# A change to a kernel

A Trainium2 kernel in Tile. Each change is traced through the code before it is run; then its result is given, and at the end why.

## The inputs

From the reference program:

~~~python
D_MODEL = 1024
BATCH = 1
SEQ = 1024
DEPTH = 2
HEAD_DIM = 64
ATTN_HEADS = 8
ATTN_KV_HEADS = 2
ATTN_GROUP = ATTN_HEADS // ATTN_KV_HEADS
WINDOW = 128
ATTN_BLOCK = 128
ROPE_THETA = 10000.0
RET_HEADS = 4
RET_DK = 64
RET_DV = 64
RET_CHUNK = 128
GLA_HEADS = 4
GLA_DK = 32
GLA_DV = 64
GLA_CHUNK = 64
GLA_GATE_RANK = 16
GLA_GATE_NORMALIZER = 16.0
EPS = 1e-6
ATTN_W = ATTN_HEADS * HEAD_DIM
RET_W = RET_HEADS * RET_DV
GLA_W = GLA_HEADS * GLA_DV
D_MIX = ATTN_W + RET_W + GLA_W
IN_SIZES = (
    ATTN_HEADS * HEAD_DIM, ATTN_KV_HEADS * HEAD_DIM, ATTN_KV_HEADS * HEAD_DIM, ATTN_W,
    RET_HEADS * RET_DK, RET_HEADS * RET_DK, RET_HEADS * RET_DV, RET_W,
    GLA_HEADS * GLA_DK, GLA_HEADS * GLA_DK, GLA_HEADS * GLA_DV, GLA_W,
    GLA_GATE_RANK,
)
D_IN = sum(IN_SIZES)
IN_SPLITS = [int(s) for s in np.cumsum(IN_SIZES)[:-1]]
kernel_name = "hymba_style_swa_retention_gla_hybrid"
_drawn_inputs = setup_inputs
def setup_inputs(seed: int = 0) -> dict:
    key = jax.random.key(seed)
    ks = jax.random.split(key, 16)
    f32 = jnp.float32
    x = jax.random.normal(ks[0], (BATCH, SEQ, D_MODEL), f32)
    c = jax.random.normal(ks[1], (BATCH, D_MODEL), f32)
    positions = jnp.broadcast_to(jnp.arange(SEQ, dtype=jnp.int32)[None, :], (BATCH, SEQ))
    w_mod = jax.random.normal(ks[2], (DEPTH, D_MODEL, 3 * D_MODEL), f32) * (0.5 * D_MODEL ** -0.5)
    b_mod = jax.random.normal(ks[3], (DEPTH, 3 * D_MODEL), f32) * 0.01
    pre_norm_gain = 1.0 + 0.02 * jax.random.normal(ks[4], (DEPTH, D_MODEL), f32)
    post_norm_gain = 1.0 + 0.02 * jax.random.normal(ks[5], (DEPTH, D_MODEL), f32)
    w_in = jax.random.normal(ks[6], (DEPTH, D_MODEL, D_IN), f32) * (D_MODEL ** -0.5)
    attn_sinks = 0.5 * jax.random.normal(ks[7], (DEPTH, ATTN_HEADS), f32)
    gla_gate_w = jax.random.normal(ks[8], (DEPTH, GLA_GATE_RANK, GLA_HEADS * GLA_DK), f32) * (GLA_GATE_RANK ** -0.5)
    gla_gate_b = 0.01 * jax.random.normal(ks[9], (DEPTH, GLA_HEADS * GLA_DK), f32)
    gla_norm_gain = 1.0 + 0.02 * jax.random.normal(ks[10], (DEPTH, GLA_DV), f32)
    w_out = jax.random.normal(ks[11], (DEPTH, D_MIX, D_MODEL), f32) * (D_MIX ** -0.5)
    return {"x": x, "c": c, "positions": positions, "w_mod": w_mod, "b_mod": b_mod,
            "pre_norm_gain": pre_norm_gain, "post_norm_gain": post_norm_gain, "w_in": w_in,
            "attn_sinks": attn_sinks, "gla_gate_w": gla_gate_w, "gla_gate_b": gla_gate_b,
            "gla_norm_gain": gla_norm_gain, "w_out": w_out}
def setup_inputs(seed=0):
    import zlib
    import numpy as np
    out = dict(_drawn_inputs(seed))
    spreads = {}
    factors = {'b_mod': 2.88,
     'pre_norm_gain': 3.588,
     'post_norm_gain': 6.445,
     'attn_sinks': 22.73,
     'gla_gate_b': 8.0,
     'gla_norm_gain': 8.0}
    for name, (base, spread) in spreads.items():
        noise = np.random.default_rng([zlib.crc32(name.encode()), seed]).standard_normal(out[name].shape)
        drawn = base * np.exp(spread * noise) if base else spread * noise
        out[name] = __import__('jax').numpy.asarray(drawn.astype(out[name].dtype))
    for name, factor in factors.items():
        out[name] = (out[name] * factor).astype(out[name].dtype)
    return out
~~~

## The kernel

This version passes the check below. Parts that the changes do not touch are left out, as marked.

~~~python
import math
from contextlib import ExitStack
import numpy as np
import concourse.bass as bass
import concourse.tile as tile
from concourse import bass_utils, mybir
from concourse._compat import with_exitstack
F32 = mybir.dt.float32
F32R = mybir.dt.float32r
I32 = mybir.dt.int32
AF = mybir.ActivationFunctionType
ALU = mybir.AluOpType
AX = mybir.AxisListType
P = 128
D = 1024
S = 1024
DEPTH = 2
NT = S // P
NP_ = NT // 2
KT = D // P
EPS = 1e-6
# ... lines 22 to 39 left out
PLACES = {0: (0, 0, 272), 1: (0, WIDE, 256), 2: (0, WIDE + SLOT, 272)}
PLACES.update({3 + i: (1, i * SLOT, 256) for i in range(4)})
PLAIN = 2
SW = dict(W00=6, T1=3, W11=4, W10=5, T2=2, T3=0, T4=1)
# ... lines 44 to 46 left out
    PLACE.append(dict(gg=_w, rg=5, rq=6, rk=_w, rv=5, gqk=6, gv=_w, kv=5, aq0=6, aq1=_w, ag0=5, ag1=_w,
                      o0=_t[0], o1=_t[1], o2=5, o3=6))
LOG_CLAMP = -24.0
def host_constants():
# ... lines 51 to 56 left out
    freq = np.concatenate([rope, ret]).astype(f)
# ... lines 58 to 78 left out
def trunk(ctx: ExitStack, tc: tile.TileContext, ins, cst, out):
    nc = tc.nc
    V, A, G, T = nc.vector, nc.scalar, nc.gpsimd, nc.tensor
    x_in, c_in, pos_in, w_mod, b_mod, pre_g, post_g, w_in, sinks, gw_in, gb_in, gn_in, w_out, w_ga, w_last, w_m0 = [
        ins[n] for n in _INS
    ]
    cp = ctx.enter_context(tc.tile_pool(name="const", bufs=1))
    bp = ctx.enter_context(tc.tile_pool(name="big", bufs=1))
    gp = ctx.enter_context(tc.tile_pool(name="work", bufs=2))
    ps = ctx.enter_context(tc.tile_pool(name="psum", bufs=3, space=bass.MemoryType.PSUM))
    dr = ctx.enter_context(tc.tile_pool(name="dram", bufs=1, space=bass.MemoryType.DRAM))
    uid = [0]
    def nm(s):
        uid[0] += 1
        return f"{s}_{uid[0]}"
    def mod_stage():
        return gp.tile([P, 512], F32, tag="sm8", name=nm("ms"), bufs=BMOD)
    def t2(dt=F32):
        return gp.tile([P, 512], dt, tag="t2", name=nm("t2"), bufs=B2)
    def t1(dt=F32):
        return gp.tile([P, 256], dt, tag="t1", name=nm("t1"), bufs=B1)
    def stage():
        return gp.tile([P, 512], F32, tag="st", name=nm("st"), bufs=BST)
    def small(w, dt=F32):
        return gp.tile([P, w], dt, tag="sm", name=nm("sm"), bufs=BS)
    def scores(name):
        t = gp.tile([P, 528], F32, tag="smx", name=nm(name), bufs=SMB)
        return t[:, 0:516].rearrange("p (h q) -> p h q", h=4)
    def mm():
        return ps.tile([P, 512], F32, tag="mm", name=nm("mm"), bufs=MMB)
    def aux(dt=F32):
        return ps.tile([P, 512], dt, tag="aux", name=nm("aux"), bufs=8 - MMB)
    def f(ap):
        return ap.bitcast(F32)
    arenas = [bp.tile([P, 2 * WIDE + SLOT], F32R, name="arena0")]
    def place(i):
        n, o, w = PLACES[i]
        return arenas[n][:, o:o + 2 * KT * w].rearrange("p (a k n) -> p a k n", a=2, k=KT)
    def both(x, y):
        return bass.AP(x.tensor, x.offset, [x.ap[0], (y.offset - x.offset, 2), (1, 256)])
    def eng(k):
        return G if EN[k] == "G" else V
    def copy(k, dst, src):
        if EN[k] == "A":
            A.activation(dst, src, AF.Copy)
# ... lines 124 to 132 left out
    def mult(dst, lhsT, rhs, start, stop, cost=None):
# ... lines 134 to 146 left out
    def transp(dst, src, idn):
        T.transpose(dst, src, idn)
        clk[0] += 0.056 if src.dtype == F32R else 0.109
    def lat(key, l):
        return L[key + "@1"] if l and key + "@1" in L else L[key]
    def job(gen):
        jobs.append([clk[0], None, gen])
    def flag(name, lat=0.0):
        flags[name] = clk[0] + lat
# ... lines 156 to 180 left out
    def await_flag(name):
        while name not in flags or flags[name] > clk[0]:
            pump()
            if name in flags and flags[name] <= clk[0]:
                break
            rs = [r for r in map(ready, jobs) if r is not None]
            if name in flags:
                rs.append(flags[name])
            assert rs, name
            clk[0] = max(clk[0], min(rs))
    def cload(name, dt=F32, eng=nc.sync):
        a = cst[name]
        t = cp.tile(list(a.shape), dt, name="c_" + name)
        eng.dma_start(t, a)
        return t
# ... lines 196 to 206 stand in the diff
    V.memset(mhalf, -0.5)
    xs = dr.tile([NT, P, D], F32, name="xs")
    mixS = dr.tile([NT, P, 2, KT, P], F32, name="mixS")
    mixF = dr.tile([NT, P, KT, P], F32, name="mixF")
    aoS = dr.tile([NT, P, 4, P], F32, name="aoS")
    sgS = dr.tile([NT, P, 256], F32, name="sgS")
    srS = dr.tile([NT, P, 256], F32, name="srS")
    tabS = dr.tile([2, 2, 32, S], F32, name="tabS")
    tabA = dr.tile([4, 32, 2, S], F32, name="tabA")
    tab = cp.tile([P, 2, S], F32, name="tab")
    modc = {}
    modg = {}
    def mod_rows(l, j, eng=nc.sync):
        rows = t1()[0:16, 0:P]
        eng.dma_start(rows[0:8, :], b_mod[l:l + 1, j * D:(j + 1) * D].rearrange("o (k p) -> (o k) p", p=P))
        eng.dma_start(rows[8:16, :], pre_g[l:l + 1, :].rearrange("o (k p) -> (o k) p", p=P))
        return rows
    def mod_rows_t(rows, pool=aux):
        pr = pool()
        transp(pr[:, 0:16], rows, ident[0:16, 0:16])
        rc = small(16)
        V.tensor_copy(rc, pr[:, 0:16])
        return rc
    def mod_cols(l, j, hh, pm, rc):
        res = modc[(l, j)]
        ks = slice(4 * hh, 4 * hh + 4)
        if j == 0:
            V.tensor_tensor(res[:, ks], pm[:, 0:4], rc[:, ks], ALU.add)
        else:
            col = small(4)
            V.tensor_tensor(col, pm[:, 0:4], rc[:, ks], ALU.add)
            V.scalar_tensor_tensor(res[:, ks], col, 1.0, rc[:, 8 + 4 * hh:12 + 4 * hh], ALU.add, ALU.mult)
    def mod_tile(l, j):
        modc[(l, j)] = cp.tile([P, KT], F32, name=nm(f"mod{j}"), tag=f"mod{j}")
    def mod_third(l, j):
        if j < 2:
            mod_tile(l, j)
            rows = mod_rows(l, j)
            yield lat("mod1", l)
            rc = mod_rows_t(rows)
        else:
            res = cp.tile([P, D], F32, name=nm("modg"), tag="modg")
            modg[l] = res
        for hh in range(2):
            c0 = j * D + 512 * hh
            acc = gp.tile([P, 512], F32, tag="acc", name=nm("acc"), bufs=1)
            if j == 2:
                G.memset(acc, 0.0)
                nc.sync.dma_start(acc[0:1, :], b_mod[l:l + 1, c0:c0 + 512])
            for k in range(KT):
# ... lines 257 to 262 left out
                yield lat("mod2", l)
            yield lat("mod3", l)
            pm = aux()
            if j < 2:
                for b in range(4):
                    mult(pm[:, b:b + 1], acc[:, b * P:(b + 1) * P], ones[:, 0:1], True, True)
                mod_cols(l, j, hh, pm, rc)
                if j == 0:
                    flag(("modh", l, hh), lat("mod4", l))
            else:
                mult(pm, allones, acc, True, True)
                gain = mod_stage()
                nc.sync.dma_start(gain, post_g[l:l + 1, 512 * hh:512 * hh + 512].to_broadcast((P, 512)))
                V.tensor_tensor(res[:, 512 * hh:512 * hh + 512], pm, gain, ALU.mult)
            yield lat("mod5", l)
        flag(("mod", l, j), lat("mod6", l))
    def mod_all(l, js, after=None):
        if after is not None:
            yield (0.0, after)
        for j in js:
            yield from mod_third(l, j)
    sincos = cp.tile([P, NT, 2, 64], F32, name="sincos")
    TWO_PI = 2.0 * math.pi
    def cw_consts(scale):
        rest = TWO_PI
        cs = []
        for _ in range(4):
            e = math.floor(math.log2(abs(rest))) if rest else 0
            q = 2.0 ** (e - 10)
            v = math.floor(rest / q) * q
            cs.append(v)
            rest -= v
# ... lines 295 to 301 stand in the diff
        V.tensor_tensor(ang.rearrange("p (t k) -> p t k", t=NT), posf.unsqueeze(2).to_broadcast((P, NT, 64)),
                        freq.unsqueeze(1).to_broadcast((P, NT, 64)), ALU.mult)
        yield
        V.tensor_scalar(nn, ang, 1.0 / (TWO_PI * 4096.0), MAGIC, ALU.mult, ALU.add)
        yield
        V.tensor_scalar(nn, nn, MAGIC, None, ALU.subtract)
        yield
        for cv in cw_consts(4096.0):
            V.scalar_tensor_tensor(ang, nn, -cv, ang, ALU.mult, ALU.add)
            yield
        V.tensor_scalar(n2, ang, 1.0 / TWO_PI, MAGIC, ALU.mult, ALU.add)
        yield
        V.tensor_scalar(n2, n2, MAGIC, None, ALU.subtract)
        yield
        for i, cv in enumerate(cw_consts(1.0)):
            V.scalar_tensor_tensor(red, n2, -cv, red if i else ang, ALU.mult, ALU.add)
            yield
        V.tensor_scalar(red, red, PIF, -PIF, ALU.min, ALU.max)
        yield
        rv = red.rearrange("p (t k) -> p t k", t=NT)
        sn, cs = sincos[:, :, 0, :], sincos[:, :, 1, :]
        A.activation(cs, rv, AF.Sin, scale=0.5)
        A.activation(sn, rv, AF.Sin)
        yield
        V.scalar_tensor_tensor(cs, cs, -2.0, cs, ALU.mult, ALU.mult)
        yield
        V.tensor_scalar(cs, cs, 1.0, None, ALU.add)
    def tables_T():
        tbs = []
        for i in range(2):
            yield L["tt1"] if i == 0 else L["tt2"]
            pt = aux()
            for t in range(4):
                transp(pt[:, t * P:(t + 1) * P], sincos[:, 4 * i + t].rearrange("p s k -> p (s k)"), ident)
            tb = t2()
            A.activation(tb, pt, AF.Copy, scale=0.125)
            ts = slice(512 * i, 512 * i + 512)
            nc.sync.dma_start(tabS[:, :, :, ts].rearrange("s c k n -> (s c k) n"), tb)
            tbs.append(tb)
        yield L["tt3"]
        for b in range(4):
            nc.sync.dma_start(tab[32 * b:32 * b + 32], tabS[:, 1].rearrange("s k n -> k s n"))
        flag("tab", L["tt6"])
        for i in range(2):
            for h in range(4):
                yield L["tt4"]
                for j in range(2):
                    nc.sync.dma_start(tabA[h, :, j, 512 * i:512 * i + 512], tbs[i][64 * j:64 * j + 32])
    gnc = cp.tile([P, DEPTH], F32, name="gnc")
# ... lines 351 to 353 left out
    def convert():
        conv, st = flying.pop(0)
        conv(*st)
    def loader(l):
        while queue or flying:
            if queue:
                n, issue, conv = queue.pop(0)
                while flying and sum(len(s) for _, s in flying) + n > LAG + 1:
                    convert()
                flying.append((conv, issue()))
                yield lat("ld1", l)
            else:
                convert()
                yield lat("ld2", l)
        loading[0] = False
    loading = [False]
    def drain():
        while queue:
            n, issue, conv = queue.pop(0)
            while flying and sum(len(s) for _, s in flying) + n > LAG + 1:
                convert()
            flying.append((conv, issue()))
        while flying:
            convert()
    def request(l, n, issue, conv):
        queue.append((n, issue, conv))
        if not loading[0]:
            loading[0] = True
            job(loader(l))
# ... lines 383 to 385 left out
    class Paced:
        def __init__(self, issue, conv):
            self.parts, self.todo, self.out = (issue, conv), list(range(4)), []
        def issue(self):
            kc = self.todo.pop(0)
            self.out.append((kc, self.parts[0](kc)))
        def convert(self):
            kc, st = self.out.pop(0)
            self.parts[1](kc, *st)
    def load(l, name, first=None):
        if l >= DEPTH:
# ... lines 397 to 399 left out
        def issue(kc):
            st = stage().rearrange("p (k n) -> p k n", k=2)
            dma("lw", st, sv[:, 2 * kc:2 * kc + 2, :])
            return (st,)
        def conv(kc, st):
            wt = unit(l, name)
            hi, lo = (wt[:, a, 2 * kc:2 * kc + 2, 0:256] for a in range(2))
            if name[0] == "o" and kc == 3:
                A.activation(hi, st, AF.Copy, scale=gnc[:, l:l + 1])
                V.scalar_tensor_tensor(lo, st, gnc[:, l:l + 1], f(hi), ALU.mult, ALU.subtract)
            else:
                if first:
                    A.activation(hi, st, AF.Copy)
                else:
                    copy(f"whi{kc}", hi, st)
                e = G if first == "AG" or name[0] == "o" and kc == 2 else eng(f"wlo{kc}")
                e.tensor_tensor(lo, st, f(hi), ALU.subtract)
            if kc == 3:
                if name == "gg" and not first:
                    gt = wt[:, :, :, 256:272]
                    st = t1()
# ... lines 421 to 429 left out
    def sw(name):
        n, o, _ = PLACES[SW[name]]
# ... lines 432 to 436 left out
    def sw_split(name, k, st, key):
        w = sw(name)
        copy("sh" + key, w[:, 0, k], st)
        eng("sl" + key).tensor_tensor(w[:, 1, k], st, f(w[:, 0, k]), ALU.subtract)
    def sw_diff(dst, i, k, x, y):
        if i and k > 1:
            V.scalar_tensor_tensor(dst, x, gnc[:, DEPTH - 1:DEPTH], y, ALU.mult, ALU.subtract)
        else:
            eng("sd").tensor_tensor(dst, x, y, ALU.subtract)
    def sw_first(name):
        def conv(k, x, y=None):
            if y is not None:
                sw_diff(x, 0, k, x, y)
            if name[0] == "W" and name[1] == "1" and k > 1:
                w, g = sw(name), gnc[:, DEPTH - 1:DEPTH]
                A.activation(w[:, 0, k], x, AF.Copy, scale=g)
                V.scalar_tensor_tensor(w[:, 1, k], x, g, f(w[:, 0, k]), ALU.mult, ALU.subtract)
            else:
                sw_split(name, k, x, f"w{k}")
            if k == 3:
                flag(("sw", name))
        for k in range(4):
            if name == "T1":
                request(DEPTH - 1, 2, lambda k=k: (sw_load(k, 0, 1), sw_load(k, 0, 0)), lambda *s, k=k: conv(k, *s))
            else:
                i, j = int(name[1]), int(name[2])
                request(DEPTH - 1, 1, lambda k=k: (sw_load(k, i, j),), lambda *s, k=k: conv(k, *s))
    def sw_second():
        drain()
        for k in range(4):
# ... lines 467 to 469 left out
            eng("sd").tensor_tensor(s2, s3, s2, ALU.add)
            sw_split("T2", k, s2, "t2")
# ... lines 472 to 474 left out
            yield L["sw1"]
        for name in ("T2", "T3", "T4"):
            flag(("sw", name))
    PASSES = ((0, 0), (1, 0), (0, 1))
    def accum(dst, lhs_of, rhs_of, ks=range(KT)):
        q = 0
        for a, b in PASSES:
            for k in ks:
                mult(dst, lhs_of(a, k), rhs_of(b, k), q == 0 and ks[0] == 0, q == 3 * len(ks) - 1 and ks[-1] == KT - 1)
# ... lines 484 to 486 left out
    def project(dst, l, t, w, n=256, ks=range(KT)):
        if ks[-1] == KT - 1:
            await_flag(("hT", l, t))
        c = slice((t % 2) * P, (t % 2) * P + P)
        h = hT[(l, t // 2)]
        accum(dst, lambda a, k: h[:, a, k, c], lambda b, k: w[:, b, k, 0:n], ks)
    def project_T(pm, l, hf, w, c):
        h0, h1 = hT[(l, 2 * hf)], hT[(l, 2 * hf + 1)]
        accum(pm.rearrange("p (s n) -> p s n", s=2), lambda a, k: w[:, a, k, c:c + P],
              lambda b, k: both(h0[:, b, k, :], h1[:, b, k, :]))
    def project_P(pm, l, p, w, c):
        h = hT[(l, p)]
        accum(pm, lambda a, k: w[:, a, k, c:c + P], lambda b, k: h[:, b, k, 0:256])
    def rstd_of(ss, w, scale, eps):
        r = small(w)
        if isinstance(eps, float):
            V.tensor_scalar(r, ss, scale, eps, ALU.mult, ALU.add)
        else:
            V.scalar_tensor_tensor(r, ss, scale, eps, ALU.mult, ALU.add)
        G.tensor_tensor(r, r, mhalf[:, :w], ALU.pow)
        return r
    def rstd2(ss):
        sst = small(1)
        V.tensor_tensor(sst, ss[:, 0:1], ss[:, 1:2], ALU.add)
        return rstd_of(sst, 1, 1.0 / D, EPS)
    hT = {}
    def squares(xt, to):
        ss = small(2)
        for j in range(2):
            A.activation(to[j], xt[j], AF.Square, accum_out=ss[:, j:j + 1])
        return ss
    def pre(l, t, xt, xn=None):
        p, tt = divmod(t, 2)
        if tt == 0:
            hT[(l, p)] = place(TOK[l][p])
        h = hT[(l, p)]
        junk = [t2(), t2()]
        r = rstd2(squares(xt, junk))
        xn = xn or junk
        for j in range(2):
            if EN[f"xn{j}"] == "A":
                A.activation(xn[j], xt[j], AF.Copy, scale=r)
            else:
                V.tensor_scalar(xn[j], xt[j], r, None, ALU.mult)
        yield lat("pre1", l)
        for j in range(2):
            yield (0.0, ("modh", l, j))
            x = aux()
            at = [x[:, i * P:(i + 1) * P] for i in range(4)]
            for k in range(4):
                transp(at[k], xn[j][:, k * P:(k + 1) * P], ident)
            hf = t2()
            for k in range(4):
                kt = 4 * j + k
                ks = slice(k * P, (k + 1) * P)
                gain, shift = modc[(l, 1)][:, kt:kt + 1], modc[(l, 0)][:, kt:kt + 1]
                if EN[f"mod{j}"] == "A":
                    A.activation(hf[:, ks], at[k], AF.Identity, scale=gain, bias=shift)
                else:
                    V.tensor_scalar(hf[:, ks], at[k], gain, shift, ALU.mult, ALU.add)
            hv = hf.rearrange("p (k n) -> p k n", k=4)
            hi = h[:, 0, 4 * j:4 * j + 4, tt * P:(tt + 1) * P]
            lo = h[:, 1, 4 * j:4 * j + 4, tt * P:(tt + 1) * P]
            A.activation(hi, hv, AF.Copy)
            eng(f"hlo{j}").tensor_tensor(lo, hv, f(hi), ALU.subtract)
        flag(("hT", l, t), 3.0)
    def pre_first(t, xt):
        yield L["pf3"] + L["pf2"] * (t - 4)
        yield from pre(0, t, xt, xt)
    def mix_tile(dt=F32R):
        return gp.tile([P, 2, KT, P], dt, tag="mx", name=nm("mx"), bufs=2)
# ... lines 558 to 570 stand in the diff
        for t in range(4):
# ... lines 572 to 585 stand in the diff
        posr = gp.tile([8, P], F32, tag="t1", name="posr", bufs=B1)
        V.tensor_copy(posr, pos_i)
        pposf = aux()
        transp(pposf[:, 0:8], posr, ident[0:8, 0:8])
        V.tensor_copy(posf, pposf[:, 0:8])
        more(1)
        A.activation(th0, c_nat, AF.Tanh, scale=0.5)
# ... lines 593 to 612 stand in the diff
            hT[(0, p)] = place(TOK[0][p])
        def products(b, ts):
            for t in ts:
                h = hT[(0, t // 2)]
# ... lines 617 to 675 stand in the diff
    causal = cload("causal")
    mask2 = cload("mask2", I32)
    curmask = cload("curmask", I32)
    rmask = cload("rmask")
    hmask = cload("hmask")
# ... lines 681 to 689 stand in the diff
        gat.append(gp.tile([P, NT * P], F32R, tag="kT1", name=nm("gaT"), bufs=1)[:, 0:512])
        G.memset(f(gat[-1]), 1.0)
    stR = cp.tile([P, 2, P], F32, name="stR")
    stG = cp.tile([P, 4, 64], F32, name="stG")
    stC = cp.tile([P, 64], F32, name="stC")
    gz = {}
    def gla_tiles():
        for b in range(2):
            z_ = mix_tile(F32).rearrange("p a k q -> p (a k q)")
            G.memset(z_, 0.0)
            if b == 0:
                gz["kx"] = z_[:, 0:1024].rearrange("p (s c q) -> p s c q", s=4, c=2)
                gz["kd"] = z_[:, 1024:1792].rearrange("p (s q) -> p s q", s=3)
            else:
# ... lines 704 to 714 stand in the diff
    for l in range(DEPTH):
        c = slice(P * l, P * l + P)
        for r in (0, 16, 32):
            nc.sync.dma_start(gwf[r:r + 16, c], gw_in[l])
        nc.sync.dma_start(gwf[48:50, c], gb_in[l:l + 1, :].to_broadcast((2, P)))
    gwv = gwf.rearrange("p (l n) -> p l n", l=2)
    G.tensor_copy(gwt, gwv)
    G.tensor_tensor(gwt[32:49], gwv[32:49], f(gwt[32:49]), ALU.subtract)
    def rotary(dst, src, nh, t, kind):
        s4 = src.rearrange("p (h c k) -> p h c k", h=nh, c=2)
        sn = sincos[:, t, 0, kind * 32:kind * 32 + 32]
        cs = sincos[:, t, 1, kind * 32:kind * 32 + 32]
        b = gp.tile([P, 256], F32, tag="tr", name=nm("tr"), bufs=1)
        b4 = b[:, 0:nh * 64].rearrange("p (h c k) -> p h c k", h=nh, c=2)
        d4 = dst.rearrange("p (h c k) -> p h c k", h=nh, c=2)
        V.tensor_tensor(d4, s4, cs.unsqueeze(1).unsqueeze(1).to_broadcast((P, nh, 2, 32)), ALU.mult)
        snb = sn.unsqueeze(1).to_broadcast((P, nh, 32))
        V.tensor_tensor(b4[:, :, 0, :], s4[:, :, 1, :], snb, ALU.mult)
        V.tensor_tensor(b4[:, :, 1, :], s4[:, :, 0, :], snb, ALU.mult)
        V.tensor_tensor(d4[:, :, 0, :], d4[:, :, 0, :], b4[:, :, 0, :], ALU.subtract)
        V.tensor_tensor(d4[:, :, 1, :], d4[:, :, 1, :], b4[:, :, 1, :], ALU.add)
    def new_kv():
        kv.clear()
        kv["kT"] = [gp.tile([P, NT * P], F32R, tag=f"kT{a}", name=nm("kT"), bufs=1) for a in range(2)]
        kv["v"] = {}
    def split(hi, lo, src):
        A.activation(hi, src, AF.Copy)
        V.tensor_tensor(lo, src, f(hi), ALU.subtract)
    def split_later(mq, q, name):
        yield lat("aq6", name[1])
        for j in range(2):
            split(mq[:, 0, j], mq[:, 1, j], q[j])
        flag(name, lat("aq2", name[1]))
    def attn_kv(l, t, pk):
        kr = t1()[:, 0:P]
        v = kv["v"]
        v[t] = gp.tile([P, P], F32, tag="va", name=nm("va"), bufs=VDB)
        A.activation(v[t], pk[:, 128:256], AF.Copy)
        rotary(kr, pk[:, 0:128], 2, t, 0)
        yield lat("kv1", l)
        pt = aux()
        transp(pt[:, 0:P], kr, ident)
        split(kv["kT"][0][:, t * P:(t + 1) * P], kv["kT"][1][:, t * P:(t + 1) * P], pt[:, 0:P])
        flag(("kT", l, t), lat("kv2", l))
    def attn_rot(l, hf, g, w_):
        sn, cs = t2(), t2()
        for s, d in ((0, sn), (1, cs)):
            nc.sync.dma_start(d, tabA[:, :, s, 512 * hf:512 * hf + 512].rearrange("h k n -> (h k) n"))
        u, w = [t2(), t2()], [t2(), t2()]
        for c in range(2):
            pm = mm()
            project_T(pm, l, hf, w_, c * P)
# ... lines 767 to 769 left out
        V.tensor_tensor(u[0], u[0], w[0], ALU.subtract)
        V.tensor_tensor(u[1], u[1], w[1], ALU.add)
        q = w
        for j in range(2):
            A.activation(q[j], u[j], AF.Copy)
# ... lines 775 to 778 left out
        kv[(hf, g)] = mq
        job(split_later(mq, q, ("q", l, hf, g)))
    def attn_run(l):
        for hf in range(2):
            for g in range(2):
                for t in range(4 * hf, 4 * hf + 4):
                    yield (lat("aq7" if hf else "aq1", l), ("q", l, hf, g))
                    yield (0.0, ("kT", l, t))
                    job(attn_q(l, t, g, kv[(hf, g)]))
    def attn_q(l, t, g, q):
        sm = scores("smx")
        V.tensor_copy(sm[:, :, 128], sink8[:, l, 4 * g:4 * g + 4])
        if t == 0:
            G.memset(sm[:, :, 0:128], -1e30)
        else:
            vd = gp.tile([P, P], F32, tag="vd", name=nm("vd"), bufs=3)
            G.tensor_tensor(vd, kv["v"][t], kv["v"][t - 1], ALU.subtract)
        pss = [aux(), aux()]
# ... lines 797 to 805 left out
        if t % 4 == 3:
            flag(("s", l, t // 4, g))
        for r in range(2):
# ... lines 809 to 812 left out
            V.copy_predicated(sv, curmask.unsqueeze(1).to_broadcast((P, 2, P)), pv[:, :, n // P - 1, :])
        mx = small(4)
        V.tensor_reduce(mx, sm, AX.X, ALU.max, negate=True)
        sums = small(4)
        for h in range(4):
            A.activation(sm[:, h, :], sm[:, h, :], AF.Exp, bias=mx[:, h:h + 1],
                         accum_out=sums[:, h:h + 1])
        rs = small(4)
        V.reciprocal(rs, sums)
        eng("pn").tensor_tensor(sm[:, :, 0:128], sm[:, :, 0:128], rs.unsqueeze(2).to_broadcast((P, 4, P)), ALU.mult)
        yield lat("aq3", l)
        pp = aux()
        for h in range(4):
            transp(pp[:, h * P:(h + 1) * P], sm[:, h, 0:128], ident)
        pf = t2()
        copy("pf0", pf, pp)
        parts = [(kv["v"][max(t - 1, 0)], pf)]
        if t > 0:
            pr = t2()
            G.affine_select(h4(pr), h4(pf), [[0, 4], [1, P]], ALU.is_ge, 0.0, base=0, channel_multiplier=-1)
# ... lines 833 to 860 left out
        ss = small(4)
# ... lines 862 to 874 left out
        A.activation(th, pg, AF.Tanh, scale=0.5)
# ... lines 876 to 902 left out
        A.activation(e, e, AF.Exp, scale=-1.0)
        A.activation(e, e, AF.Ln, bias=1.0)
# ... lines 905 to 1023 left out
        pm = mm()
# ... lines 1025 to 1096 left out
        pm = mm()
# ... lines 1098 to 1100 left out
        A.activation(yg, pm, AF.Square, accum_out=ss[:, nh:nh + 1])
# ... lines 1102 to 1127 left out
    def finish(l, t, ss, yg, r=None):
        r = rstd2(ss) if r is None else r
        xt = [t2(), t2()]
# ... lines 1131 to 1162 left out
    class Pair:
# ... lines 1164 to 1195 left out
        def late(self):
# ... lines 1197 to 1213 left out
        def summed(yg, bank, s, ss, nh, c=slice(0, 512)):
# ... lines 1215 to 1318 left out
    def layer(l):
# ... lines 1320 to 1353 left out
        for p in range(NP_):
            last = p == NP_ - 1
# ... lines 1356 to 1394 left out
        def do_gv(p):
            for t in (2 * p, 2 * p + 1):
                pm = mm()
                project(pm[:, 0:256], l, t, used(l, "gv"))
                vs[t] = t1()
                copy("gv", vs[t], pm[:, 0:256])
                if t % 2:
                    job(gla_core(l, p, qks[p], (vs[t - 1], vs[t])))
                pump()
            if p == NP_ - 1:
                load(l, "aq1")
        def do_kv(p):
            if p == 0:
                new_kv()
            for t in (2 * p, 2 * p + 1):
                pk = mm()
                project(pk[:, 0:256], l, t, used(l, "kv"))
                job(attn_kv(l, t, pk))
# ... lines 1413 to 1425 left out
        job(attn_run(l))
        mx = {}
        def rows(d, hf, *i):
            return d[(slice(4 * hf, 4 * hf + 4), slice(None)) + i].rearrange("t p q -> p t q")
        def gate(g, hf, kk, pm):
            k = 2 * g + kk
            th = t2()
            A.activation(th, pm, AF.Tanh, scale=0.5)
            V.scalar_tensor_tensor(th, th, 1.0, pm, ALU.add, ALU.mult)
            for t in range(4 * hf, 4 * hf + 4):
                yield (0.0, ("ao", l, t, g))
            ao = t2()
            dma("lao", ao.rearrange("p (t q) -> p t q", t=4), rows(aoS, hf, k))
            yield lat("ag1", l)
            V.scalar_tensor_tensor(ao, th, 0.5, ao, ALU.mult, ALU.mult)
            mh, ml = t2(F32R), t2(F32R)
# ... lines 1442 to 1444 left out
            if l == DEPTH - 1:
                t0 = max(PLAIN - 4 * hf, 0)
                if t0 < 4:
                    dma("sm0", rows(mixF, hf, k)[:, t0:4], tiles(ao, slice(t0, 4)))
                ts = slice(0, min(t0 + 1, 4)) if t0 else slice(0, 4, 2)
            copy("mg", tiles(mh, ts), tiles(ao, ts))
            eng("mgl").tensor_tensor(tiles(ml, ts), tiles(ao, ts), tiles(f(mh), ts), ALU.subtract)
            for a, m in ((0, mh), (1, ml)):
                dma(f"sm{a}", rows(mixS, hf, a, k)[:, ts], tiles(f(m), ts))
            for t in range(4 * hf, 4 * hf + 4):
                flag(("mix1", l, t, k), lat("lay1", l))
        for hf in range(2):
            for g in range(2):
                attn_rot(l, hf, g, used(l, f"aq{g}"))
                pump()
                if hf:
                    if l == DEPTH - 1 and g == 0:
                        sw_first("W00")
                    else:
                        load(l, ("o3", "ag1")[g])
        for hf in range(2):
            for g in range(2):
                for kk in range(2):
                    pm = mm()
                    project_T(pm, l, hf, used(l, f"ag{g}"), kk * P)
                    job(gate(g, hf, kk, pm))
                    pump()
                if hf and not g:
                    if l == DEPTH - 1:
# ... lines 1474 to 1476 left out
            if not hf:
                if l == DEPTH - 1:
# ... lines 1479 to 1483 left out
        if l == DEPTH - 1:
# ... lines 1485 to 1488 left out
        for t in range(NT - 2):
            mx[t + 1] = load_mix(l, t + 1)
            ss = small(2)
            yg = [t2(), t2()]
            for nh in range(2):
                y_half(l, t, nh, mx[t], ss, yg[nh])
            job(finish(l, t, ss, yg))
            pump()
        hold = {}
        for t in range(NT - 2, NT):
            if t + 1 < NT:
                mx[t + 1] = load_mix(l, t + 1)
            hold[t] = (mx[t], small(2), [t2(), t2()])
            y_half(l, t, 0, hold[t][0], hold[t][1], hold[t][2][0])
        load(l + 1, "gg")
        for t in range(NT - 2, NT):
            r = None
            if t == NT - 1:
                r = y_last(l, hold[t][0], hold[t][1], hold[t][2][1])
            else:
                y_half(l, t, 1, hold[t][0], hold[t][1], hold[t][2][1])
            job(finish(l, t, hold[t][1], hold[t][2], r))
            pump()
        load(l + 1, "rg")
        load(l + 1, "rq")
    new_ga()
# ... lines 1515 to 1521 stand in the diff
    while jobs:
        clk[0] = max(clk[0], min(r for r in map(ready, jobs) if r is not None))
# ... lines 1524 to 1530 stand in the diff
FIXED = ("PE", "Activation", "DVE", "Pool", "SP")
_INS = ["x", "c", "positions", "w_mod", "b_mod", "pre_norm_gain", "post_norm_gain", "w_in", "attn_sinks",
        "gla_gate_w", "gla_gate_b", "gla_norm_gain", "w_out", "w_ga", "w_last", "w_m0"]
def kernel(**inputs):
    import concourse.bacc as _bacc
    nc = _bacc.Bacc("TRN2", target_bir_lowering=False, num_devices=1, dynamic_dma_scratch_size=1024)
    arrays, ins, cst = {}, {}, {}
    heads = np.arange(512).reshape(2, 4, 64).transpose(1, 0, 2).reshape(-1)
    icols, orows = np.arange(D_IN), np.arange(D)
    icols[AG:AG + 512], orows[0:512] = AG + heads, heads
# ... lines 1541 to 1544 left out
    def blocks(a, starts, n):
        return np.stack([a[:, :, c:c + n].reshape(-1, KT, P, n).transpose(0, 2, 1, 3) for c in starts], 1)
    inputs["w_in"] = blocks(w_in, [c for _, c in UNITS[:NIN]], 256)
    inputs["w_ga"] = blocks(w_in, [GA], 16)[:, 0]
    inputs["w_out"] = blocks(w_out, [c for _, c in UNITS[NIN:]], 256)[:DEPTH - 1]
    inputs["w_last"] = w_out[DEPTH - 1].reshape(KT, P, 2, 512).transpose(2, 0, 1, 3)
    inputs["w_m0"] = np.asarray(inputs["w_mod"])[0, :, :2 * D].reshape(P, KT, 2, KT, P).transpose(3, 0, 1, 2, 4)
    inputs["w_mod"] = np.asarray(inputs["w_mod"]).reshape(DEPTH, P, KT, 3, 2, 512).transpose(0, 3, 4, 1, 2, 5)
# ... lines 1553 to 1560 left out
    out = nc.dram_tensor("out_0_dram", (1, S, D), F32, kind="ExternalOutput").ap()
# ... lines 1562 to 1566 left out
~~~

## The check

Each version is built for the chip and then run in the instruction-level simulator with its race detector on. The run must end, and the outputs must be finite and agree with the reference within bounds. A version can fail by a data race, a semaphore race, a deadlock, NaN or inf, wrong values, a read of memory that it has not written, or a refusal by the build. The simulator fills memory that was never written with NaN and refuses most reads of bytes that still belong to an earlier tile. Tile gives a tile its slot at its first write; tiles of one tag take their slots in the order in which the code first writes them, while other ready work may be reordered; a deadlock over slots is found when the kernel is built.

## Change 1, to the kernel above

~~~diff
--- before.py
+++ after.py
@@ -196,11 +196,8 @@
     c_nat = small(8)
     nc.sync.dma_start(c_nat, c_in.rearrange("o (p k) -> p (o k)", p=P))
     ident = cload("ident", eng=A)
-    ones = cload("ones", eng=A)
-    allones = ones[:, 0:1].to_broadcast((P, P))
     pos_i = gp.tile([8, P], I32, tag="t1", name="posi", bufs=B1)
     A.dma_start(pos_i, pos_in.rearrange("o (t p) -> (o t) p", p=P))
-    freq = cload("freq", eng=A)
     c_act = cp.tile([P, 8], F32, name="c_act")
     th0 = small(8)
     mhalf = cp.tile([P, 4], F32, name="mhalf")
@@ -295,7 +292,7 @@
         return [v * scale for v in cs]
     MAGIC = 1.5 * 2.0 ** 23
     posf = small(8)
-    def tables():
+    def tables(freq):
         PIF = float(np.nextafter(np.float32(math.pi), np.float32(0)))
         tmp = mix_tile(F32).rearrange("p a k q -> p (a k q)").rearrange("p (i n) -> p i n", i=4)
         ang, nn, n2, red = (tmp[:, i] for i in range(4))
@@ -558,13 +555,17 @@
     def x_pair():
         xm = mix_tile(F32).rearrange("p a k q -> p (a k q)")
         return [xm[:, 1024 * i:1024 * i + 1024] for i in range(2)]
+    late = []
     def first_stage():
         for j in range(2):
             mod_tile(0, j)
         shift, gain = modc[(0, 0)], modc[(0, 1)]
-        rws = [mod_rows(0, j, A) for j in range(2)]
+        rows = t1()[0:24, 0:P]
+        A.dma_start(rows[0:16, :], b_mod[0:1, 0:2 * D].rearrange("o (k p) -> (o k) p", p=P))
+        A.dma_start(rows[16:24, :], pre_g[0:1, :].rearrange("o (k p) -> (o k) p", p=P))
         w = place(PLACE[0]["gg"])
         low = t1()[:, 0:128].rearrange("p (k n) -> p k n", k=KT)
+        freq = cload("freq", eng=A)
         A.dma_start(low, w_ga[0])
         xk = [gp.tile([P, D], F32, tag=f"kT{t}", name=nm("xk"), bufs=1) for t in range(2)]
         xe = xk + x_pair()
@@ -572,14 +573,15 @@
             nc.sync.dma_start(xe[t], x_in[0, t * P:(t + 1) * P, :])
         wm = bp.tile([P, 4 * SLOT], F32, tag="arena1", name="wm").rearrange("p (b k n) -> p b k n", b=KT, k=KT)
         gg, rg = load(0, "gg", "AG"), load(0, "rg", "AV")
-        for b in range(KT):
+        gg.issue()
+        def wm_load(b):
             for i in range(2):
                 nc.sync.dma_start(wm[:, b, 4 * i:4 * i + 4], w_m0[b, :, 4 * i:4 * i + 4].rearrange("p k j n -> p k (j n)"))
-            if b in (0, 2, 4, 5):
+        for b in range(KT - 1):
+            wm_load(b)
+            if b in (1, 3, 4):
                 gg.issue()
-        for _ in range(4):
-            rg.issue()
-        sin = tables()
+        sin = tables(freq)
         def more(n):
             for _ in range(n):
                 next(sin, None)
@@ -593,20 +595,26 @@
         V.scalar_tensor_tensor(c_act, th0, 1.0, c_nat, ALU.add, ALU.mult)
         V.tensor_scalar(c_act, c_act, 0.5, None, ALU.mult)
         more(2)
-        rc = [mod_rows_t(r_) for r_ in rws]
+        pr = aux()
+        transp(pr[:, 0:24], rows, ident[0:24, 0:24])
+        rc = small(24)
+        V.tensor_copy(rc, pr[:, 0:24])
         base = small(8)
-        V.tensor_scalar(base, rc[1][:, 0:8], 1.0, None, ALU.add)
+        V.tensor_scalar(base, rc[:, 8:16], 1.0, None, ALU.add)
         sel = small(1)
         V.tensor_reduce(sel, ident[:, 0:97:32], AX.X, ALU.add)
-        more(1)
         for t in range(4):
-            ss = squares([xe[t][:, 512 * j:512 * j + 512] for j in range(2)], [t2(), t2()])
-            r = rstd2(ss)
-            if t == 0:
+            ss = small(1)
+            A.activation(wm[:, KT - 1, 4 * (t % 2):4 * (t % 2) + 4].rearrange("p k n -> p (k n)"), xe[t], AF.Square, accum_out=ss)
+            r = rstd_of(ss, 1, 1.0 / D, EPS)
+            if t == 3:
                 A.activation(w[:, 0, :, 256:272], low, AF.Copy)
                 V.tensor_tensor(w[:, 1, :, 256:272], low, f(w[:, 0, :, 256:272]), ALU.subtract)
-            more(2)
             V.tensor_scalar(xe[t], xe[t], r, None, ALU.mult)
+        gg.convert()
+        wm_load(KT - 1)
+        for _ in range(4):
+            rg.issue()
         acc = [aux() for _ in range(4)]
         pm = aux()
         for p in range(2):
@@ -617,59 +625,64 @@
                 c = slice((t % 2) * P, (t % 2) * P + P)
                 for i, (x, y) in enumerate(((0, 0), (0, 1), (1, 0))):
                     mult(acc[t][:, 0:272], h[:, x, b, c], w[:, y, b, 0:272], b == 0 and i == 0, b == KT - 1 and i == 2)
-        for b in range(KT):
-            last = b == KT - 1
-            at = mm()
+        def turn(b):
+            at = [mm(), mm()]
             for t in range(4):
-                transp(at[:, t * P:(t + 1) * P], xe[t][:, b * P:b * P + P], ident)
+                transp(at[t // 2][:, t % 2 * P:t % 2 * P + P], xe[t][:, b * P:b * P + P], ident)
             for k in range(KT):
                 g = k % 4
                 mult(pm[32 * g:32 * g + 32, 0:256], c_act[:, k:k + 1].to_broadcast((P, 32)), wm[:, b, k], k < 4, k > 3, 0.11)
+            return at
+        at = turn(0)
+        for b in range(KT):
             row = t1()
             A.activation(row, pm[:, 0:256], AF.Copy)
-            if b and not last:
-                products(b - 1, (0, 1))
+            if b:
+                products(b - 1, (0,))
             c0 = 256 + 2 * b
             for j in range(2):
                 mult(pm[:, c0 + j:c0 + j + 1], row[:, j * P:(j + 1) * P], sel, True, True)
-            V.scalar_tensor_tensor(gain[:, b:b + 1], pm[:, c0 + 1:c0 + 2], base[:, b:b + 1], rc[1][:, 8 + b:9 + b],
+            V.scalar_tensor_tensor(gain[:, b:b + 1], pm[:, c0 + 1:c0 + 2], base[:, b:b + 1], rc[:, 16 + b:17 + b],
                                    ALU.add, ALU.mult)
-            V.tensor_tensor(shift[:, b:b + 1], pm[:, c0:c0 + 1], rc[0][:, b:b + 1], ALU.add)
-            hf = t2()
-            hv, av = (y.rearrange("p (s n) -> p s n", s=2) for y in (hf, at))
-            hi, lo = (both(hT[(0, 0)][:, a, b, 0:256], hT[(0, 1)][:, a, b, 0:256]) for a in range(2))
-            if last:
-                A.activation(hi, av, AF.Identity, scale=gain[:, b:b + 1], bias=shift[:, b:b + 1])
-                V.tensor_scalar(hf, at, gain[:, b:b + 1], shift[:, b:b + 1], ALU.mult, ALU.add)
-            else:
-                A.activation(hf, at, AF.Identity, scale=gain[:, b:b + 1], bias=shift[:, b:b + 1])
-                A.activation(hi, hv, AF.Copy)
-            V.tensor_tensor(lo, hv, f(hi), ALU.subtract)
+            V.tensor_tensor(shift[:, b:b + 1], pm[:, c0:c0 + 1], rc[:, b:b + 1], ALU.add)
+            for p in range(2):
+                hf = t1()
+                hi, lo = (hT[(0, p)][:, a, b, 0:256] for a in range(2))
+                if p:
+                    V.tensor_scalar(hf, at[p][:, 0:256], gain[:, b:b + 1], shift[:, b:b + 1], ALU.mult, ALU.add)
+                    V.tensor_copy(hi, hf)
+                else:
+                    A.activation(hf, at[p][:, 0:256], AF.Identity, scale=gain[:, b:b + 1], bias=shift[:, b:b + 1])
+                    A.activation(hi, hf, AF.Copy)
+                V.tensor_tensor(lo, hf, f(hi), ALU.subtract)
             if b:
-                products(b - 1, range(4) if last else (2, 3))
-            if b % 2 == 0:
+                products(b - 1, (1, 2, 3))
+            if b < KT - 1:
+                at = turn(b + 1)
+            if b in (0, 2, 4):
                 gg.convert()
-            if b == 0:
-                more(2)
-            elif b == 1:
+            if b < 6:
                 more(1)
-            elif b == 2:
-                more(2)
-                A.activation(th0, c_nat, AF.Tanh, scale=0.5)
         arenas.append(bp.tile([P, 4 * SLOT], F32R, tag="arena1", name="arena1"))
         for _ in range(4):
             rg.convert()
         products(KT - 1, range(4))
+        x6 = gp.tile([P, D], F32, tag="kT0", name=nm("xk"), bufs=1)
+        for t, xt in zip(range(4, NT), x_pair() + [x6]):
+            nc.sync.dma_start(xt, x_in[0, t * P:(t + 1) * P, :])
+            late.append([xt[:, 512 * j:512 * j + 512] for j in range(2)])
+        late.append([t2(), t2()])
+        for j in range(2):
+            nc.sync.dma_start(late[3][j], x_in[0, 7 * P:8 * P, 512 * j:512 * j + 512])
         for j in range(2):
             flag(("modh", 0, j))
-        flag("tables", 2.0)
         for t in range(4):
             flag(("hT", 0, t))
+        late.append(sin)
         return acc
     def late_x():
-        for t, xt in zip(range(4, NT), x_pair() + x_pair()):
-            nc.sync.dma_start(xt, x_in[0, t * P:(t + 1) * P, :])
-            job(pre_first(t, [xt[:, 512 * j:512 * j + 512] for j in range(2)]))
+        for t in range(4, NT):
+            job(pre_first(t, late[t - 4]))
         pump()
     with tc.manual_schedule(engines={getattr(mybir.EngineType, e) for e in FIXED}):
         first = first_stage()
@@ -681,9 +694,6 @@
     reps = cload("reps")
     vdec = cload("vdec")
     cdt = cload("cdt")
-    for r in range(2):
-        nc.sync.dma_start(gnc[64 * r:64 * r + 64], gn_in.rearrange("l k -> k l"))
-    V.tensor_scalar(gnc, gnc, 0.5, None, ALU.mult)
     kv = {}
     gat = []
     def new_ga():
@@ -704,11 +714,24 @@
                 gz["sc"] = [z_[:, 1024 * j:1024 * j + 1024].rearrange("p (c h q) -> p c h q", c=2, h=4)
                             for j in range(2)]
     sink8 = cp.tile([P, 2, 8], F32, name="sink8")
-    sinkn = small(16)
-    nc.sync.dma_start(sinkn, sinks.rearrange("(o a) b -> o (a b)", o=1).to_broadcast((P, 16)))
-    for l in range(DEPTH):
-        V.tensor_copy(sink8[:, l].rearrange("p (m r) -> p m r", r=2),
-                      sinkn[:, 8 * l:8 * l + 8].rearrange("p (r m) -> p m r", r=2))
+    def table_job(sin):
+        yield L["tb1"]
+        for _ in sin:
+            yield L["tb2"]
+        yield from tables_T()
+    ones = cload("ones")
+    allones = ones[:, 0:1].to_broadcast((P, P))
+    def late_consts():
+        yield 10.0
+        sinkn = small(16)
+        nc.sync.dma_start(sinkn, sinks.rearrange("(o a) b -> o (a b)", o=1).to_broadcast((P, 16)))
+        for r in range(2):
+            nc.sync.dma_start(gnc[64 * r:64 * r + 64], gn_in.rearrange("l k -> k l"))
+        yield 8.0
+        V.tensor_scalar(gnc, gnc, 0.5, None, ALU.mult)
+        for l in range(DEPTH):
+            V.tensor_copy(sink8[:, l].rearrange("p (m r) -> p m r", r=2),
+                          sinkn[:, 8 * l:8 * l + 8].rearrange("p (r m) -> p m r", r=2))
     gwt = cp.tile([P, 2, P], F32R, name="gwt")
     gwf = t1()
     G.memset(gwf, 0.0)
@@ -1515,7 +1538,8 @@
     for t in range(4):
         job(gla_logits(0, t, first[t][:, 0:256], first[t][:, 256:272]))
     job(gla_log(0, 0))
-    job(tables_T())
+    job(table_job(late[4]))
+    job(late_consts())
     late_x()
     for l in range(DEPTH):
         layer(l)
@@ -1524,7 +1548,7 @@
         pump()
 B2, B1, BS, BST, MMB, SMB, BMOD = 10, 8, 11, 5, 3, 3, 3
 EN = {"shw0": "V", "shw1": "A", "shw2": "A", "shw3": "A", "slw0": "V", "slw1": "G", "slw2": "V", "slw3": "G", "sht2": "A", "sht3": "A", "sht4": "A", "slt2": "V", "slt3": "G", "slt4": "G", "sd": "V", "mh0": "A", "mh1": "A", "mh2": "A", "mh3": "A", "mf": "A", "ms0": "V", "ms1": "V", "ms2": "V", "ms3": "V", "yg0": "V", "yg1": "V", "ml0": "V", "ml1": "V", "ml2": "V", "ml3": "V", "mod0": "A", "mod1": "V", "qst": "S", "smh": "A", "sml": "S", "sm0": "S", "sm1": "S", "lao": "S", "sao": "S", "lmix": "S", "ssg": "S", "lsg": "S", "ssr": "S", "lsr": "S", "lx": "S", "sx": "A", "lw": "S", "lwm": "S", "whi0": "V", "whi1": "A", "whi2": "A", "whi3": "A", "wlo0": "V", "wlo1": "V", "wlo2": "V", "wlo3": "G", "xn0": "V", "xn1": "V", "hlo0": "V", "hlo1": "V", "rot0": "V", "rot1": "V", "rdec": "V", "kslo": "V", "qslo": "V", "vlo": "G", "kT": "A", "qT": "A", "sprev": "A", "pn": "G", "pf0": "A", "aoc": "A", "hng": "V", "mh": "A", "gso": "V", "mg": "V", "mgl": "V", "rT": "A", "rv": "A", "gv": "A", "gk": "A", "ak0": "V", "ak1": "V", "ak2": "V", "ak3": "V", "kd0": "G", "kd1": "G", "kd2": "G", "kx1": "G", "kx2": "G", "kx3": "V", "kx4": "V", "qb": "G", "stx": "V"}
-L = {"tt6": 3.0, "sw1": 0.45, "ld1": 1.34, "ld2": 1.2, "ld1@1": 1.35, "ld2@1": 1.31, "swW00": 0.0, "swT1": 0.0, "swW11": 0.34, "swW10": 0.4, "tt1": 7.12, "tt2": 1.62, "tt3": 0.84, "tt4": 1.15, "tb1": 12.59, "tb2": 0.89, "rq1": 6.5, "pf3": 11.64, "pf1": 6.18, "pf2": 5.11, "mod1": 4.6, "mod2": 3.86, "mod3": 12.15, "mod4": 6.79, "mod5": 3.18, "mod6": 9.21, "pre1": 7.44, "kv1": 3.56, "kv2": 5.4, "aq1": 6.0, "aq7": 6.12, "ag1": 6.23, "aq2": 2.4, "aq6": 5.2, "aq3": 10.48, "aq4": 7.36, "aq5": 4.92, "hn1": 8.56, "hn2": 2.85, "gz1": 10.94, "gz2": 9.73, "gl1": 2.76, "gd3": 16.72, "gc1": 0.81, "gc2": 1.64, "gc3": 1.94, "gc4": 1.17, "gc6": 1.32, "gc5": 1.06, "rc1": 0.8, "rc2": 2.64, "rc3": 5.87, "rc4": 4.72, "fin1": 6.58, "lay1": 1.0, "gc4@1": 1.09, "mod2@1": 4.0, "mod3@1": 15.1, "mod5@1": 3.36, "mod6@1": 4.11, "pre1@1": 7.83, "kv1@1": 3.37, "kv2@1": 5.28, "aq1@1": 4.66, "aq7@1": 5.28, "ag1@1": 7.05, "aq2@1": 0.82, "aq6@1": 6.35, "aq3@1": 11.11, "aq4@1": 5.23, "aq5@1": 5.22, "hn1@1": 7.81, "hn2@1": 2.85, "gz1@1": 13.93, "gz2@1": 10.64, "gl1@1": 4.6, "gd3@1": 15.9, "gc1@1": 0.31, "gc2@1": 1.94, "gc3@1": 1.33, "gc6@1": 0.86, "gc5@1": 0.94, "rc1@1": 0.0, "rc2@1": 0.87, "rc3@1": 2.72, "rc4@1": 2.98, "fin1@1": 4.28, "lay1@1": 1.54}
+L = {"tt6": 3.0, "sw1": 0.45, "ld1": 1.34, "ld2": 1.2, "ld1@1": 1.35, "ld2@1": 1.31, "swW00": 0.0, "swT1": 0.0, "swW11": 0.34, "swW10": 0.4, "tb1": 6.0, "tb2": 0.9, "tt1": 8.0, "tt2": 1.62, "tt3": 0.84, "tt4": 1.15, "rq1": 6.5, "pf3": 0.3, "pf2": 2.6, "mod1": 4.6, "mod2": 3.86, "mod3": 12.15, "mod4": 6.79, "mod5": 3.18, "mod6": 9.21, "pre1": 7.44, "kv1": 3.56, "kv2": 5.4, "aq1": 6.0, "aq7": 6.12, "ag1": 6.23, "aq2": 2.4, "aq6": 5.2, "aq3": 10.48, "aq4": 7.36, "aq5": 4.92, "hn1": 8.56, "hn2": 2.85, "gz1": 10.94, "gz2": 9.73, "gl1": 2.76, "gd3": 16.72, "gc1": 0.81, "gc2": 1.64, "gc3": 1.94, "gc4": 1.17, "gc6": 1.32, "gc5": 1.06, "rc1": 0.8, "rc2": 2.64, "rc3": 5.87, "rc4": 4.72, "fin1": 6.58, "lay1": 1.0, "gc4@1": 1.09, "mod2@1": 4.0, "mod3@1": 15.1, "mod5@1": 3.36, "mod6@1": 4.11, "pre1@1": 7.83, "kv1@1": 3.37, "kv2@1": 5.28, "aq1@1": 4.66, "aq7@1": 5.28, "ag1@1": 7.05, "aq2@1": 0.82, "aq6@1": 6.35, "aq3@1": 11.11, "aq4@1": 5.23, "aq5@1": 5.22, "hn1@1": 7.81, "hn2@1": 2.85, "gz1@1": 13.93, "gz2@1": 10.64, "gl1@1": 4.6, "gd3@1": 15.9, "gc1@1": 0.31, "gc2@1": 1.94, "gc3@1": 1.33, "gc6@1": 0.86, "gc5@1": 0.94, "rc1@1": 0.0, "rc2@1": 0.87, "rc3@1": 2.72, "rc4@1": 2.98, "fin1@1": 4.28, "lay1@1": 1.54}
 CHUNK = 7
 LAG = 2
 VDB = 8
~~~

### Trace

1. Hunks in order.
   - Preamble: the `ones` and `freq` loads leave it.
   - `tables` takes `freq` as an argument.
   - `first_stage`: one `rows` tile of 24 rows (tag t1) replaces two. `freq` loads on A. `gg.issue` and `rg.issue` are re-paced (tag st, 5 slots). wm block 7 is loaded late, after serving as junk output for Square.
   - One transpose makes `rc = small(24)`, and `ss` becomes `small(1)`.
   - `turn(b)` uses two `mm` banks of 3. The hi/lo split goes per pair with t1 tiles. `more` advances the tables fewer steps.
   - x4 and x5 go to an mx tile, x6 to tag kT0, x7 to two t2 tiles. `late` carries these and `sin`. `flag("tables", 2.0)` goes.
   - The gnc and sink8 setup moves to job `late_consts`. `ones` is loaded later. `table_job` replaces `tables_T`. L is retimed and loses pf1.

2. `rows`. `rows[0:16]` takes `b_mod[0:1, 0:2 * D]`, 16 rows of 128: rows 0-7 are the shift, rows 8-15 the scale. `rows[16:24]` takes pre_g. The transpose of [24,128] with `ident[0:24, 0:24]` fills `pr[:, 0:24]`, and the copy covers exactly those columns. Consumers read `rc[:, 8:16]` for base, `rc[:, 16 + b:17 + b]` for gain and `rc[:, b:b + 1]` for shift. That matches the old `rc[1]` and `rc[0]` columns. A DMA destination starting at partition 16 is ordinary.

3. Square into wm. `wm[:, KT - 1, 4 * (t % 2):4 * (t % 2) + 4]` flattens to 4*256 = 1024 floats, the width of `xe[t]`. Are these bytes read as weights too early? Block 7 is loaded by `wm_load(KT - 1)`, coded after the t loop, and only `turn(7)` reads it. Tile orders the DMA after the Squares as a write after write. The SP queue stalls there, but the Squares need only the x loads, which stand earlier on SP. No cycle. `accum_out` covers all 1024 elements, so `rstd_of(ss, 1, 1.0 / D, EPS)` equals the old sum of two halves.

4. Stage slots. gg issues: one before the loop, then b = 1, 3, 4, so four (slots 0-3). rg issues: rg0 takes slot 4. rg1 needs the first `gg.convert()`, which is coded before it. rg2 needs the convert at b = 0, and rg3 the one at b = 2. Do those converts need a DMA behind rg2 or rg3 on SP? They read gg stages already loaded. Behind rg3 on SP stand x4 to x7 only. The matmuls between read wm 0-7, all ahead of rg0. The wait resolves.

5. gg converts: one, then b = 0, 2, 4, so four in all. Chunk kc covers k = 2kc and 2kc+1. `products(0)` at b = 1 reads chunk 0, converted before the loop. `products(2)` at b = 3 reads chunk 1 (b = 0). `products(4)` at b = 5 reads chunk 2 (b = 2). `products(6)` at b = 7 reads chunk 3 (b = 4). Columns 256:272 are filled at t == 3, before any product.

6. PSUM. `acc` has four aux and `pm` one, and aux has 8 - 3 = 5 banks. `pr` and `pposf` are read out before. mm: turn(0) takes banks 0 and 1. turn(1) takes 2 and then a bank of turn(0), whose readers are coded before `at = turn(b + 1)`. turn(7) is the last. No slot waits on a later instruction.

7. `pm` accumulation. In turn(b), k = 0..3 start quadrants 0..3 and k = 4..7 add. The `sel` matmuls start in the same bank and clear its bits. Is a group still open at that point? Both passes are complete, and `row` has copied columns 0:256. turn(b+1) clears bits, not data, and gain and shift are read before it in code. Columns reach 256 + 14 + 1 = 271. Under the Trainium skill's PSUM page, `first_mm` clears bits only, so nothing is lost. Tile serialises the V and A reads of the bank against PE.

8. Split per pair. `at[p][:, 0:256]` holds tokens 2p and 2p+1, since `at[t // 2][:, t % 2 * P...]` wrote them. hi is `hT[(0, p)][:, 0, b, 0:256]`, shape [128,256], the same as `hf`. A handles p = 0 and V handles p = 1, and lo is hf minus hi on V. `products(b-1, (0,))` and then `(1, 2, 3)` cover four tiles, and the final call covers block 7 with stop. Both engines now read different banks.

9. t1 has 8 slots. pos_i, rows, low and posr die before the loop, and each b needs three short-lived tiles. `small` has 11: c_nat, th0, posf, rc, base and sel, plus ss/r pairs that free quickly. The 12th to 14th tiles meet c_nat and th0 (spent after c_act) and posf (read in the first tables step).

10. The tables generator. Yields: ang, nn, nn, 4, n2, n2, 4, clip, Sin, cs, so 16 yields and 17 advances. Old: 1 + 2 + 1 + 8 + 5 = 17. New: 1 + 2 + 6 = 9, leaving 8. `table_job` drains the rest after 6.0 at 0.9 each, so sincos is complete about 13 us into the job clock, and only then runs `tables_T`. Its reads are therefore ordered. Could `rotary` be emitted sooner? Its printed caller `attn_kv` follows the kv projections. The retention callers are left out; L gives rq1 = 6.5 after a projection. This margin is not fully visible.

11. mx has 2 slots: x2/x3, then the tables tmp, then x4/x5 in the slot of x2/x3, whose readers (turn 7) are coded earlier. `gla_tiles` needs both afterwards. The old form held both slots through pre_first at 11.64 + 5.11*(t-4), near 27 us at t = 7. The new form frees tmp near 13 us and x4/x5 after pre(5), so later takers meet less holding.

12. x6 in kT0: xe[0] is last read in turn(7). pre_first(6) starts at 0.3 + 5.2 = 5.5. `ret_q` takes kT0 first, at p = 0, and `new_kv` claims it at `attn_kv`'s first write. `new_ga` uses kT1, whose xe[1] is spent. x7 holds 2 of 10 t2. `zip` pairs 4, 5, 6 with three tiles, `late[3]` is x7 and `late[4]` is sin, so the indices agree.

13. Moved names. `ones` is read in `mod_third`, a job, and is bound before the printed pumps. sink8 is written about 18 us in, and `attn_q` needs a q flag from `attn_rot`, after all pair loops. gnc is first needed by an "o" unit at kc == 3, also late. No printed line awaits "tables" or reads L["pf1"]; the left-out lines cannot be checked.

14. Space: tag sm grows from 64 to at most 96 bytes, so 11*32 = 352 bytes. The full total cannot be formed.

15. Weighing: no printed line gives a certain fault. The riskiest new access is the sincos read under the later table job, next to wm block 7 as junk. The second is closed by the order Square, `wm_load(KT - 1)`, turn(7). The first rests on job timing, with `yield from tables_T()` ordering its own reads. The forecast is a pass, with some risk from unseen waits on "tables", early rotary and space.

Verdict before the run: it passes the check (chance of passing: 77 in 100).

### Result

The version passed the check. It also gave the right result on a Trainium2 chip.

## Why change 1 passed

A near version produced NaN or inf:

~~~text
NonfiniteError: aux_446_2677 has 5 nan elements, 0.030517578125%
~~~

From that version to this one:

~~~diff
--- before.py
+++ after.py
@@ -575,11 +575,11 @@
         gg, rg = load(0, "gg", "AG"), load(0, "rg", "AV")
         gg.issue()
-        for b in range(KT):
+        def wm_load(b):
             for i in range(2):
                 nc.sync.dma_start(wm[:, b, 4 * i:4 * i + 4], w_m0[b, :, 4 * i:4 * i + 4].rearrange("p k j n -> p k (j n)"))
+        for b in range(KT - 1):
+            wm_load(b)
             if b in (1, 3, 4):
                 gg.issue()
-        for _ in range(4):
-            rg.issue()
         sin = tables(freq)
         def more(n):
@@ -613,4 +613,7 @@
             V.tensor_scalar(xe[t], xe[t], r, None, ALU.mult)
         gg.convert()
+        wm_load(KT - 1)
+        for _ in range(4):
+            rg.issue()
         acc = [aux() for _ in range(4)]
         pm = aux()
~~~

The easiest place to break is wm block 7. The Squares use `wm[:, KT - 1, 4 * (t % 2):4 * (t % 2) + 4]` as junk output: 1024 floats each, so even and odd t together cover all 2048 floats of the block. What keeps it right is `wm_load(KT - 1)`, coded after the t loop and before `turn(7)`. Tile tracks the overlap, so the DMA waits for the Squares and the matmuls wait for the DMA.

The near version loads every block in `for b in range(KT):`, ahead of the Squares. The same tracking then faithfully orders the wrong sequence: load, overwrite, read. The modulation matmuls of b = 7 multiply `c_act` with squares of x, about 1 in size and never negative, in place of small weights. Shift and gain of that block become far too large.

The message names only 5 NaN elements in an aux tile. Likely the oversized activations overflow further on, in a job using `aux()`; no printed line ties that tile to a statement.

Moving the four `rg.issue()` calls is not shown to matter to the NaN. Placed after `gg.convert()`, rg1 asks for its stage slot after the convert that frees one. The deciding rule, that tile dependencies follow code order, comes from the code and Tile's tracking.

The trace in hindsight. The forecast was right. Step 3 decided it: it named block 7 as junk space and closed it with the late load, which is what the near version lacks.

Step 4 is false in "Behind rg3 on SP stand x4 to x7 only". In code order, later `nc.sync` loads such as `cload("causal")` and the rest of the kernel's SP traffic stand there too. The conclusion holds, because the stages being converted are loaded ahead of rg2 and rg3.

The counts recompute: 17 table advances before, 9 now, 8 left; pm columns up to 271; 352 bytes more for tag sm.

Steps 10 and 13 rested partly on left-out lines and on job timing. The pass settles early rotary reads, waits on "tables" and the uncertain space total for this build.

To carry over. When a change borrows a buffer as junk output before its real contents are needed, check that the load of those contents is coded after the last junk write and before the first real read; dependency tracking preserves code order even when that order is wrong.
